# A change to a kernel

A Trainium2 kernel in raw Bass. Each change is traced through the code before it is run; then its result is given, and at the end why.

## The inputs

From the reference program:

~~~python
D_MODEL = 1024
BATCH = 1
SEQ = 256
DEPTH = 2
HEAD_DIM = 64
ROPE_DIM = HEAD_DIM // 4
ROPE_THETA = 500000.0
NORM_EPS = 1e-6
Q_BLOCK = 128
SCALE = HEAD_DIM ** -0.5
NEG = -1e30
FORCE = 1e9
NSA_HEADS = 5
CMP_BLOCK = 32
CMP_STRIDE = 16
CMP_HIDDEN = 128
SLC_BLOCK = 64
SLC_TOPN = 16
WIN = 512
DSA_HEADS = 5
IDX_HEADS = 8
IDX_DIM = 32
IDX_ROPE_DIM = IDX_DIM // 4
DSA_TOPK_MAX = 256
DIL_PAIRS = ((128, 1), (512, 4), (2048, 16))
DIL_HEADS_PER_GROUP = 2
DIL_HEADS = len(DIL_PAIRS) * DIL_HEADS_PER_GROUP
DIL_KEYS = DIL_PAIRS[0][0] // DIL_PAIRS[0][1] + 1
D_MIX = (NSA_HEADS + DSA_HEADS + DIL_HEADS) * HEAD_DIM
D_FF = 2816
CONV_WIDTH = 3
IN_SPLITS = (
    NSA_HEADS * HEAD_DIM,
    HEAD_DIM, HEAD_DIM,
    HEAD_DIM, HEAD_DIM,
    HEAD_DIM, HEAD_DIM,
    3 * NSA_HEADS,
    DSA_HEADS * HEAD_DIM, HEAD_DIM, HEAD_DIM,
    IDX_HEADS * IDX_DIM, IDX_DIM, IDX_HEADS,
    DIL_HEADS * HEAD_DIM, DIL_HEADS * HEAD_DIM, DIL_HEADS * HEAD_DIM,
)
DEPTH_2 = 1
def setup_inputs(seed=0):
    out = dict(first_inputs(seed))
    for name, value in second_inputs(seed + 1).items():
        if name != "x":
            out[name + "_2"] = value
    return out
def setup_inputs(seed=0):
    import zlib
    import numpy as np
    out = dict(_drawn_inputs(seed))
    spreads = {}
    factors = {'cmp_pos': 4.847,
     'conv_b': 3.905,
     'lru_b_a_2': 64.0,
     'lru_b_x_2': 52.181,
     'hgrn_norm_2': 3.982,
     'lru_conv_b_2': 4.097}
    for name, (base, spread) in spreads.items():
        noise = np.random.default_rng([zlib.crc32(name.encode()), seed]).standard_normal(out[name].shape)
        drawn = base * np.exp(spread * noise) if base else spread * noise
        out[name] = jnp.asarray(drawn.astype(out[name].dtype))
    for name, factor in factors.items():
        out[name] = (out[name] * factor).astype(out[name].dtype)
    return out
~~~

## The kernel

This version passes the check below. Parts that the changes do not touch are left out, as marked.

~~~python
from contextlib import ExitStack
from itertools import zip_longest
import numpy as np
import concourse.bass as bass
from concourse import mybir
F32 = mybir.dt.float32
F32R = mybir.dt.float32r
BF16 = mybir.dt.bfloat16
ALU = mybir.AluOpType
ACT = mybir.ActivationFunctionType
AX = mybir.AxisListType
D = 1024
# ... lines 13 to 15 left out
NEG = -1e30
CH = 2048
RAW = 4
SPL = 3
AHEAD = SPL - 1
PIECE = 256
FIRST = 136
# ... lines 23 to 29 stand in the diff
def second_layout():
    at, n = {}, 0
    for name, w in (("lp", 8), ("lcw", 8), ("lcb", 2), ("psc", 2),
                    ("scw", 6), ("hn", 256), ("wa", 256), ("wx", 256), ("pw", 256), ("rcnt", 512), ("reset", 256)):
        at[name] = (n, w)
        n += w
    return at, n
def param_layout():
    at, n = {"ident": (0, 128), "n10": (128, 8)}, FIRST
# ... lines 39 to 46 left out
        n += w
    return at, n
def gates_of(first, half):
    if first:
        return () if half else (0, 1, 2, 3)
    return (2 * half, 2 * half + 1)
def stream_plan():
# ... lines 54 to 63 stand in the diff
            if j:
                plan.append(("d", l, "down", j - 1, 0, CH))
        plan.append(("d", l, "down", 10, 0, CH))
    plan += [("t", 2, "tok", 0, k, CH) for k in range(2)]
    plan += [("f", 2, "in", j, 0, CH) for j in (4, 3, 0, 1, 2, 7, 8, 9)]
    for k in BRANCHES:
        for half in range(2):
            plan += [("t", 2, "gate", k, q, CH) for q in gates_of(k == BRANCHES[0], half)]
            if k != BRANCHES[0]:
                plan.append(("b", 2, "branch", k, half, CH // 2))
            elif not half:
                plan.append(("b", 2, "branch", k, 0, CH))
    plan += [("t", 2, "out", n, k, CH) for k in range(2) for n in range(2)]
    for j in range(16):
        plan.append(("f", 2, "up", j, 0, CH))
# ... lines 79 to 100 left out
    def wait_ge(self, sem, value):
        if self.seen.get(sem.name, 0) < value:
            self.e.wait_ge(sem, value)
            self.seen[sem.name] = value
# ... lines 105 to 109 left out
def program(nc, wst, prm, msk, prm2, gains, lvl, x, out):
    ctx = ExitStack()
    with ctx:
        def sb(name, shape, dt=F32):
# ... lines 114 to 116 left out
        plan = stream_plan()
        tile_at = {entry[1:5]: m for m, entry in enumerate(plan)}
# ... lines 119 to 122 left out
        whi = sb("whi", [128, SPL, CH], F32R)
        wlo = sb("wlo", [128, SPL, CH], F32R)
# ... lines 125 to 127 left out
        hh, hl = hb2[:, :, 0, :], hb2[:, :, 1, :]
# ... lines 129 to 133 left out
        PQ = sb("PQ", [128, 2 * PCOLS + 22 * L])
        P = PQ[:, 0:2 * PCOLS].rearrange("p (t c) -> p t c", t=2)
        QT = PQ[:, 2 * PCOLS:].rearrange("p (j q) -> p j q", q=L)
        gb = sb("gb", [128, D])
        rl = sb("rl", [128, 2, 512])
# ... lines 139 to 147 left out
        PB = [ctx.enter_context(nc.psum_tensor(f"pb{i}", [128, 512], F32)) for i in range(8)]
# ... lines 149 to 154 left out
        ident = par("ident")
# ... lines 156 to 176 left out
        norm_of = {n: nscr[i % 2] for i, n in enumerate(
# ... lines 178 to 225 left out
        def mixed_at(b):
            if b < 2:
                return gh[:, b, :, :], gl[:, b, :, :]
            return hh[:, 2 * b:2 * b + 2, :], hl[:, 2 * b:2 * b + 2, :]
# ... lines 230 to 233 left out
        def branch_summed(n, half, t):
            m = branch_tile(n, half)
            if n == 0 and not (half and t):
                return half_used, (m, half, t)
            return (used if t else half_used), (m,)
        def branch_bank(n, half, t):
            return t + (2 if n else 2 * half)
        MERGEB = ((4, 5), (0, 1))
# ... lines 242 to 254 stand in the diff
            VQ, "lo_v x_new mean_sq hl_done proj1 roped qk_v zeroed pos_done scored cmp_v maxed normed selected "
                "mix_hl pt_v dve ff_sum ff_conv ff_glu gl_done level_w picked b_used divisor")
        lo_g, powed, zero_g, roped_g, ones_set, pool = pool_all = signals(GQ, "lo_g powed zero_g roped_g ones_set pool")
        every = [*pe_all, *act_all, *dve_all, *pool_all]
        s_raw = [sem(f"s_raw{i}") for i in range(RAW)]
        s_xh = [sem("s_x0"), sem("s_x1")]
        s_prm, s_msk, s_out, s_prm2, s_lvl, s_gb = (sem(n) for n in ("s_prm", "s_msk", "s_out", "s_prm2", "s_lvl", "s_gb"))
        s_first, s_half = sem("s_first"), sem("s_half")
        def is_raw(m):
            return plan[m][0] == "raw"
# ... lines 265 to 268 left out
        def on_pool(m):
            _, l, name, j, _, _ = plan[m]
            if l < 2:
                return name == "out" and (j or plan[m][4]) or name == "in" and j in (2, 3, 5)
            if name == "gate":
                n = BRANCHES.index(j)
                return n == 1 or (plan[m][4] > 0 if n == 0 else plan[m][4] % 2 == 0)
            return name == "branch" or name == "out" and j == 0 or name == "tok" and plan[m][4] == 1
        def lo_of(m):
            return lo_g if on_pool(m) else lo_v
        def split_slot(m):
            return nth[m] % SPL
# ... lines 281 to 291 stand in the diff
        def tiles_before(m):
            return m + AHEAD + RAW
        R, SW, KB, KD, CT = 0, 9, 11, 12, 18
        IQ, IK, KCV, U = 15, 17, 18, 6
        def full(slot, c, scale=1.0):
            return (c, 128, scale, [(slot, 0, 0, 128)])
        turn_pairs = {
# ... lines 299 to 387 left out
        def tensor_program(e):
            q = TQ
            free = [None] * 8
            def bank_free(b):
                if free[b] is not None:
                    q.wait_ge(*free[b])
            def weights_ready(m):
                q.wait_ge(*hi[m])
                q.wait_ge(*lo_of(m)[m])
            def keep_warm(n, bank):
                q.wait_ge(*dve["warm"])
                bank_free(bank)
                for i in range(n):
                    mm = e.matmul(PB[bank][:, :], PT[:, 1, 0:128], PT[:, 1, :], start=True, stop=True)
                mm.then_inc(*warm_mm())
            def turn_half(n, h, *ts):
                q.wait_ge(s_first, 16)
                for t in ts:
                    q.wait_ge(*stream_ready(n, t, h))
                    for i in range(4):
# ... lines 408 to 410 left out
                        k = 4 * h + i
                        mm = e.transpose(PB[b][:, i % 2 * L + t * 128:i % 2 * L + t * 128 + 128],
                                         X[:, t, k * 128:k * 128 + 128], ident)
                        if t and i % 2:
                            mm.then_inc(*turned(n, 2 * h + i // 2))
                            free[b] = hl_done[n, k]
# ... lines 417 to 423 stand in the diff
                for k in ks:
                    high, low = source(k0 + k)
                    if not high_first:
                        q.wait_ge(*ready[k0 + k])
                    else:
                        q.wait_ge(*high_first[(k0 + k) // 2])
                    e.matmul(o, high[:, s], wh[:, k, :], start=first and k == 0, stop=False)
                    mm = e.matmul(o, high[:, s], wl[:, k, :], start=False, stop=False)
                    if not high_first:
                        mm = e.matmul(o, low[:, s], wh[:, k, :], start=False, stop=last and k == 3)
                if between:
                    between()
                for k in range(4) if high_first else ():
                    q.wait_ge(*ready[k0 + k])
                    mm = e.matmul(o, source(k0 + k)[1][:, s], wh[:, k, :], start=False, stop=last and k == 3)
                if ks[-1] == 3:
                    mm.then_inc(*(used(m) if t else half_used(m)))
            def weights_high_first(m, bank, k0, first, pieces, ready, between=None):
                wh, wl = (w.rearrange("p (k c) -> p k c", k=4) for w in parts(m))
# ... lines 443 to 455 left out
                mm.then_inc(*half_used(m))
# ... lines 457 to 459 left out
            def features(m, bank, j, k0, k1, ready):
                wh, wl = (w.rearrange("p (k c) -> p k c", k=8) for w in parts(m))
# ... lines 462 to 471 left out
                if k1 == 8:
                    mm.then_inc(*(used(m) if j else half_used(m)))
            def features_high_first(m, bank, ready, high):
                wh, wl = (w.rearrange("p (k c) -> p k c", k=8) for w in parts(m))
# ... lines 476 to 485 left out
                mm.then_inc(*half_used(m))
# ... lines 487 to 489 left out
            def wide_features(m, bank, j, k0, k1, ready):
                wh, wl = (w.rearrange("p (k c) -> p k c", k=8) for w in parts(m))
# ... lines 492 to 501 left out
                if k1 == 8:
# ... lines 503 to 505 left out
                    mm.then_inc(*(used(m) if j else half_used(m)))
            def wide_by_k(m, banks, ready):
                wh, wl = (w.rearrange("p (k c) -> p k c", k=8) for w in parts(m))
# ... lines 509 to 511 left out
                for k in range(8):
                    q.wait_ge(*ready[k])
                    for low in ((False, True) if k < 7 else (True, False)):
                        for j in range(2):
# ... lines 516 to 518 left out
                            else:
                                mm = e.matmul(PB[b][:, :], wh[:, k, s], hb2[:, k, :, :].rearrange("p i q -> p (i q)"),
                                              start=k == 0, stop=k == 7)
                                if k == 7:
                                    mm.then_inc(*(used(m) if j else half_used(m)))
            def wide(m, banks, ready):
                wh, wl = (w.rearrange("p (k c) -> p k c", k=8) for w in parts(m))
                for j in range(2):
                    s = slice(j * 128, j * 128 + 128)
                    both, high = PB[banks[j]][:, :], PB[banks[j]][:, 0:L]
                    if j == 0:
                        q.wait_ge(*hi[m])
# ... lines 531 to 540 left out
                    mm.then_inc(*(used(m) if j else half_used(m)))
            def down(m, j, last):
                wh, wl = (w.rearrange("p (k c) -> p k c", k=2) for w in parts(m))
# ... lines 544 to 548 left out
                for t in range(2):
# ... lines 550 to 558 left out
                    mm.then_inc(*(used(m) if t else half_used(m)))
            def down_quarter(l, t, n):
                j = LAST_DOWN[l]
                m = tile_at[l, "down", j, 0]
                wh, wl = (w.rearrange("p (k c) -> p k c", k=2) for w in parts(m))
# ... lines 564 to 570 left out
                mm.then_inc(*(used(m) if t and n else half_used(m, t, n)))
                if l < 2:
                    free[DOWNB[t, n]] = x_new[("down", l), t, n]
            def spread_scales(n, bank):
# ... lines 575 to 577 left out
                for t in range(2):
                    q.wait_ge(*diag[n, t])
# ... lines 580 to 582 left out
            def layer(l):
# ... lines 584 to 592 left out
                def evicted(b):
                    q.wait_ge(*proj(l, b, 0))
                    q.wait_ge(*proj(l, b, 1))
                def transposed(first, last):
                    for n in range(first, last + 1):
# ... lines 598 to 602 left out
                        mm.then_inc(*mm_qk(l, n))
# ... lines 604 to 618 left out
                def compress():
# ... lines 620 to 622 left out
                    for c in range(2):
# ... lines 624 to 630 left out
                        mm.then_inc(*mm_cmp(m))
# ... lines 632 to 685 left out
            def attention(l, transposed, evicted):
# ... lines 687 to 712 left out
                def scores(p):
# ... lines 714 to 726 left out
                    for products in zip_longest(*(score_products(j) for j in js)):
                        for j, product in zip(js, products):
                            if product:
                                o, query, key, last = product
                                mm = e.matmul(o, query, key, start=False, stop=last)
                                if last:
                                    mm.then_inc(*mm_score(l, j))
                    for j in js:
                        free[j % 2] = exped[l, j]
                def turned(p):
                    for j in halves_of(p):
# ... lines 738 to 742 left out
                        mm.then_inc(*mm_pt(l, j))
# ... lines 744 to 758 left out
                def values(p, *banks):
# ... lines 760 to 770 left out
                    mm.then_inc(*mm_val(l, p))
                def hidden_turned():
# ... lines 773 to 777 left out
                    mm.then_inc(*mm_kv(l, "hidden"))
                def keys_and_values():
# ... lines 780 to 783 left out
                    e.matmul(PB[4][0:80, 384:448], h5, w2p[:, 64:128], start=True, stop=True).then_inc(*mm_kv(l, "kv"))
                    free[4] = cmp_v[l, "vbd"]
                def compressed_scores():
# ... lines 787 to 794 left out
                    mm.then_inc(*mm_cs(l))
                    free[5] = cmp_v[l, "scores"]
                def compressed_turned():
                    q.wait_ge(*cmp_v[l, "softmax"])
                    bank_free(5)
                    for t in range(2):
                        mm = e.transpose(PB[5][0:80, 128 * t:128 * t + 128], ce[:, 80 * t:80 * t + 80], ident)
                    mm.then_inc(*mm_ce(l))
# ... lines 803 to 825 stand in the diff
                part(2, 0, 0)
                part(2, 0, 1)
                hidden_turned()
                scores(0)
                part(2, 1, 0)
                keys_and_values()
                part(2, 1, 1, (0, 1))
# ... lines 833 to 835 left out
                turned(0)
# ... lines 837 to 839 left out
                turned(1)
# ... lines 841 to 846 left out
                q.wait_ge(*ce_turned[l])
# ... lines 848 to 852 left out
                turned(3)
                scores(4)
                part(3, 1, 1)
                values(3)
                scores(5)
                turned(4)
                scores(6)
                evicted(3)
                q.wait_ge(*roped_g[l, "qc"])
                transposed(11, 12)
                values(4, 6)
                turned(5)
                scores(7)
                values(5)
                turned(6)
# ... lines 868 to 874 stand in the diff
                out_half(0, 0, 1)
# ... lines 876 to 882 stand in the diff
                values(9)
                out_half(1, 0, 1)
                free[4], free[5], free[6], free[7] = (mix_hl[l, b] for b in range(4))
                out_half(0, 1, 0)
                out_half(0, 1, 1)
                out_half(1, 1, 0)
                turn_half(("n2", l), 0, 0, 1)
                out_half(1, 1, 1)
                for b, bank in OUTB.items():
                    free[bank] = x_new[("out", l), b[0], b[1]]
                turn_half(("n2", l), 1, 0)
            def second_block():
                n = ("mp", 2)
                raw_high, raw_low = [hh_done[n, b] for b in range(4)], [hl_done[n, k] for k in range(8)]
                high, mp = [hh_done["in", b] for b in range(4)], [hl_done["in", k] for k in range(8)]
# ... lines 898 to 912 left out
                def proj(j, bank, drained):
                    by_features(tile_at[2, "in", j, 0], bank, mp)
                    free[bank] = drained
# ... lines 916 to 963 left out
                def scan_turned():
# ... lines 965 to 971 left out
                    mm.then_inc(*mm_small("scan turned"))
# ... lines 973 to 1007 left out
                def branch(n, half):
                    m = branch_tile(n, half)
                    c = 0 if n else 1024 * half
                    wh, wl = (w[:, c:c + 1024].rearrange("p (k c) -> p k c", k=2) for w in parts(m))
# ... lines 1012 to 1077 left out
        def scalar_program(e):
# ... lines 1079 to 1089 left out
            def square_half(n, h):
                ss = norm_of[n][:, 0:4]
                for t in range(2):
                    q.wait_ge(*stream_ready(n, t, h))
                    e.activation(squared(n, t, h), X[:, t, 512 * h:512 * h + 512], ACT.Square,
                                 scale=1.0 / 32, accum_out=ss[:, 2 * t + h:2 * t + h + 1]).then_inc(*squares(n, t, h))
            def high_half(n, h, gain):
                q.wait_ge(*((s_first if n == ("n1", 0) else s_prm), 16))
                for b in (2 * h, 2 * h + 1):
                    q.wait_ge(*turned[n, b])
                    for i in range(2):
                        k = 2 * b + i
                        a = e.activation(hh[:, k, :], PB[TURNB[n[0]][h][b % 2]][:, i * L:i * L + L], ACT.Copy,
                                         scale=gain[:, k:k + 1])
                    a.then_inc(*hh_done(n, b))
            def diagonal(n):
                for t in range(2):
                    q.wait_ge(*powed[n, t])
                    e.activation(PT[:, 0, 128 * t:128 * t + 128], ident, ACT.Copy,
                                 scale=norm_of[n][:, 6 + t:7 + t]).then_inc(*diag(n, t))
            def layer(l):
                def project(b, t, bank):
                    c0, w = BLOCKS[b]
                    q.wait_ge(*(used if t else half_used)[tile_at[l, "in", b, 1]])
                    q.wait_ge(*powed[("n1", l), t])
                    e.activation(P[:, t, c0:c0 + w], PB[bank][:, 0:w], ACT.Copy,
                                 scale=norm_of["n1", l][:, 6 + t:7 + t]).then_inc(*proj0(l, b, t))
                def transposed(n):
                    b = PAIRB[n]
                    q.wait_ge(*mm_qk[l, n])
                    for i, (c, w, scale, copies) in enumerate(turn_pairs[n]):
                        for slot, r0, r1, rows in copies:
                            a = e.activation(QT[r1:r1 + rows, slot, :], PB[b][r0:r0 + rows, i * L:i * L + L], ACT.Copy,
                                             scale=scale)
                    a.then_inc(*qk_a(l, n))
                def indexer(t):
                    n = 128 * (t + 1)
                    q.wait_ge(*mm_idx[l, t])
                    for h in range(4):
                        if h >= 2:
                            q.wait_ge(*scored[l, t, h - 2])
                        elif t == 0:
                            q.wait_ge(*scored[l, 1, h + 2])
                        e.activation(rl[:, h % 2, 0:2 * n], PB[4 + h][:, 0:2 * n], ACT.Relu,
                                     scale=0.0625).then_inc(*relu(l, t, h))
                if l == 0:
                    high_half(("n1", 0), 0, par("n10"))
                    for c in range(0, CH, 1024):
                        q.wait_ge(*(landed(0) if c else (s_half, 16)))
                        e.activation(whi[:, 0, c:c + 1024], raw[:, 0, c:c + 1024],
                                     ACT.Copy).then_inc(*(hi(0) if c else hi("first")))
# ... lines 1141 to 1152 left out
                for t in range(2):
                    q.wait_ge(*proj(l, 0, t))
                e.activation(gs, P[:, :, C_G:C_G + 15], ACT.Exp, scale=-1.0).then_inc(*gate_exp(l))
# ... lines 1156 to 1177 left out
                if l == 0:
                    e.activation(lam6[0], par("lam"), ACT.Abs).then_inc(*act())
                    q.wait_ge(*q.prev)
                    e.activation(lam6[1], lam6[0], ACT.Exp, scale=-1.0).then_inc(*act("lam"))
                for j in range(11):
                    ahead(l, "up", j, 0)
                    for i in range(2):
                        q.wait_ge(*(used if i else half_used)[tile_at[l, "up", j, 0]])
                        if j:
                            q.wait_ge(*ff_conv[l, j - 1])
                        e.activation(ua[:, i, :], PB[i][:, L:2 * L], ACT.Copy).then_inc(*ff_low(l, j, i))
# ... lines 1189 to 1198 left out
                    for i in range(2):
                        q.wait_ge(*(used if i else half_used)[tile_at[l, "up", 11 + j, 0]])
                        e.activation(uu[:, i, :], PB[2 + i][:, L:2 * L], ACT.Copy).then_inc(*ff_low(l, j, 2 + i))
# ... lines 1202 to 1204 left out
                    e.activation(th[:, :, :], cc[:, :, :], ACT.Tanh, scale=0.5).then_inc(*ff_tanh(l, j))
                    q.wait_ge(*ff_glu[l, j])
                    if j >= 2:
                        q.wait_ge(*used[tile_at[l, "down", j - 2, 0]])
                    e.activation(gh[:, j % 2, :, :], th[:, :, :], ACT.Copy).then_inc(*gh_done(tile_at[l, "down", j, 0]))
                ahead(l, "down", 9, 0)
            def attention(l, transposed, project):
                def weights(p, i=None):
                    for j in halves_of(p) if i is None else halves_of(p)[i:i + 1]:
# ... lines 1214 to 1216 left out
                        if p >= 3:
                            q.wait_ge(*mm_pt[l, end_of(p - 3)])
                        if k == DI and t == 0:
                            c = segment(k, hs[0], t)[0]
                            e.activation(weights_at(j)[:, 0:3 * n], PB[b][:, 0:3 * n], ACT.Exp, bias=nm[:, c:c + 1],
                                         accum_out=den[:, c:c + 1]).then_inc(*exped(l, j))
# ... lines 1223 to 1226 left out
                        a.then_inc(*exped(l, j))
# ... lines 1228 to 1237 left out
                def turned(p):
                    for j in halves_of(p):
# ... lines 1240 to 1242 left out
                        q.wait_ge(*mm_pt[l, j])
                        if p >= 2:
                            q.wait_ge(*mm_val[l, p - 2])
                        e.activation(turned_at(j)[:, 0:n], PB[2 + j % 2][:, 0:n], ACT.Copy).then_inc(*pt_a(l, j))
# ... lines 1247 to 1259 left out
                def mixed(b):
                    q.wait_ge(*mm_val[l, 5 if b < 2 else LAST])
                    e.activation(mixed_at(b)[0], PB[4 + b][:, :].rearrange("p (k q) -> p k q", k=2),
                                 ACT.Copy).then_inc(*mix_hh(l, b))
                ahead(l, "in", 2, 0)
                q.wait_ge(*cmp_v[l, "gelu in"])
                e.activation(h3, h2, ACT.Tanh, scale=float(np.sqrt(2.0 / np.pi))).then_inc(*tanh_h(l))
# ... lines 1267 to 1272 left out
                e.activation(ce, ce, ACT.Exp, scale=-1.0).then_inc(*act(l, "ce"))
# ... lines 1274 to 1279 left out
                q.wait_ge(*mm_ce[l])
                e.activation(QT[0:80, CT, :], PB[5][0:80, 0:256], ACT.Copy).then_inc(*ce_turned(l))
# ... lines 1282 to 1285 left out
                turned(2)
                turned(3)
# ... lines 1288 to 1291 left out
                turned(4)
                weights(5, 1)
                transposed(11)
                weights(6)
                ahead(l, "in", 3, 1)
                turned(5)
                weights(7)
                mixed(0)
# ... lines 1300 to 1307 stand in the diff
                ahead(l, "out", 0, 0)
                shared()
                weights(9)
                turned(7)
                turned(8)
                ahead(l, "out", 1, 0)
                turned(9)
                mixed(2)
                mixed(3)
            def post_square(n, t, c, done):
                q.wait_ge(*done(t, c))
                e.activation(E[:, 2 * t + c, :], PB[DOWNB[t, c]][:, :], ACT.Square, scale=1.0 / 32,
                             accum_out=norm_of[n][:, 2 * t + c:2 * t + c + 1]).then_inc(*squares(n, t, c))
            def keep_y(n, src):
                if n >= 2:
                    q.wait_ge(*used[branch_tile(n - 2, 1)])
                e.activation(gh[:, n % 2, :, :], src, ACT.Copy).then_inc(*gh_done("y", n))
            def second_block():
# ... lines 1326 to 1334 left out
                for b in range(4):
                    q.wait_ge(*dve["scaled", b])
                    q.wait_ge(*used[tile_at[2, "tok", 0, b // 2]])
                    e.activation(hh[:, 2 * b:2 * b + 2, :], scaled[:, 2 * b:2 * b + 2, :], ACT.Copy).then_inc(*hh_done("in", b))
                ahead(2, "in", 4, 0)
                for t in range(2):
                    q.wait_ge(*used[tile_at[2, "tok", 0, 1]])
                    e.activation(vt[:, t, :], PB[4 + t][:, 0:256], ACT.Copy, scale=norm_of[n][:, 6 + t:7 + t])
                    q.wait_ge(*dve["half scales"])
                    e.activation(g1[:, t, :], PB[4 + t][:, 256:512], ACT.Tanh,
                                 scale=norm_of[n][:, t:t + 1]).then_inc(*act("tokens", t))
                def scan_branch():
                    ab, l1 = dd
                    q.wait_ge(*used[tile_at[2, "in", 4, 0]])
                    e.activation(ab, halves(6), ACT.Abs).then_inc(*act())
                    q.wait_ge(*q.prev)
                    e.activation(l1, ab, ACT.Exp, scale=-1.0).then_inc(*act())
# ... lines 1352 to 1356 left out
                    q.wait_ge(*used[tile_at[2, "in", 3, 0]])
                    e.activation(qs, halves(7), ACT.Copy).then_inc(*act("q"))
# ... lines 1359 to 1370 left out
                    for f in range(2):
                        q.wait_ge(*mm_small["between", f])
                        e.activation(sc[:, f, :], PB[4 + f][:, 0:256], ACT.Copy).then_inc(*act("between", f))
# ... lines 1374 to 1380 left out
                    q.wait_ge(*mm_small["scan turned"])
# ... lines 1382 to 1390 left out
                q.wait_ge(*used[tile_at[2, "in", 0, 0]])
                for f in range(2):
                    a = e.activation(xc[:, f, :], PB[0][:, 256 * f:256 * f + 256], ACT.Identity,
                                     scale=lcw[:, 4 * f + 3:4 * f + 4], bias=lcb[:, f:f + 1])
                a.then_inc(*act("xc"))
                ahead(2, "in", 1, 0)
                q.wait_ge(*used[tile_at[2, "in", 1, 0]])
# ... lines 1398 to 1401 left out
                e.activation(th[:, :, :], th[:, :, :], ACT.Tanh, scale=float(np.sqrt(2.0 / np.pi))).then_inc(*act("gelu"))
                q.wait_ge(*used[tile_at[2, "in", 2, 0]])
                e.activation(xp, halves(2), ACT.Copy).then_inc(*act("pool in"))
# ... lines 1405 to 1417 left out
                q.wait_ge(*used[tile_at[2, "in", 8, 0]])
                e.activation(pr, halves(0), ACT.Copy).then_inc(*act("conv in"))
# ... lines 1420 to 1426 left out
                e.activation(xc, xc, ACT.Sqrt, scale=-1.0).then_inc(*act("lru root"))
# ... lines 1428 to 1430 left out
                def merged_high(half):
                    for b in (2 * half, 2 * half + 1):
                        q.wait_ge(*mm_small["merged", b])
                        e.activation(merged_at(b)[0], halves(MERGEB[half][b % 2]), ACT.Copy,
                                     scale=0.5).then_inc(*hh_done("merged", b))
                going = True
                for n, k in enumerate(BRANCHES):
                    for half in range(2):
                        for qq in gates_of(n == 0, half):
# ... lines 1440 to 1442 left out
                            if n == 0 and qq == 0:
                                q.wait_ge(*mm_small["pool"])
                                q.wait_ge(*dve["pool diff"])
                                for f in range(2):
                                    a = e.activation(s4[:, f, :], PB[6][:, 256 * f:256 * f + 256], ACT.Copy,
                                                     scale=psc[:, f:f + 1])
# ... lines 1449 to 1453 left out
                            for t in range(2) if qq % 2 else ():
                                q.wait_ge(*(used if t else half_used)[tile_at[2, "gate", k, qq]])
                                if n >= 2:
                                    q.wait_ge(*(b_used[0, qq // 2, t] if n == 2 else b_used[1, qq // 2, t, "sum"]))
                                e.activation(GT[:, n % 2, t, 512 * (qq // 2):512 * (qq // 2) + 512],
                                             PB[gate_bank(n, qq // 2, t)][:, :], ACT.Tanh,
                                             scale=0.5).then_inc(*gated(n, qq // 2, t))
# ... lines 1461 to 1480 left out
                for j in range(16):
# ... lines 1482 to 1487 left out
                    if j >= 2:
                        q.wait_ge(*used[tile_at[2, "down", j - 2, 0]])
# ... lines 1490 to 1501 left out
        def vector_program(e):
# ... lines 1503 to 1578 left out
            def layer(l):
                def project(b, bank):
                    c0, w = BLOCKS[b]
                    q.wait_ge(*used[tile_at[l, "in", b, 1]])
                    q.wait_ge(*powed[("n1", l), 1])
                    e.tensor_scalar(P[:, 1, c0:c0 + w], PB[bank][:, 0:w], norm_of["n1", l][:, 7:8], None,
                                    ALU.mult).then_inc(*proj1(l, b))
# ... lines 1586 to 1593 left out
                def indexer(t):
                    n = 128 * (t + 1)
                    for h in range(4):
                        q.wait_ge(*relu[l, t, h])
                        for i in range(2):
# ... lines 1599 to 1606 left out
                            v.then_inc(*(scored(l, t, h) if i else dve()))
# ... lines 1608 to 1631 left out
                if l == 0:
# ... lines 1633 to 1637 left out
                    v.then_inc(*dve("squares"))
                    q.wait_ge(s_first, 16)
                    low_half(n1, 0, par("n10"))
                    for c in range(0, CH, 1024):
                        q.wait_ge(*(hi[0] if c else hi["first"]))
# ... lines 1643 to 1647 left out
                    q.wait_ge(*dve["squares"])
                    for t in range(2):
                        q.wait_ge(*squares[n1, t, 1])
# ... lines 1651 to 1663 left out
                q.wait_ge(*proj(l, 0, 0))
                q.wait_ge(*proj(l, 0, 1))
# ... lines 1666 to 1670 left out
                q.wait_ge(*gate_exp[l])
# ... lines 1672 to 1693 left out
                q.wait_ge(*mm_qk[l, 5])
                for t in range(2):
                    q.wait_ge(*proj(l, 1, t))
# ... lines 1697 to 1701 left out
                q.wait_ge(*mm_cmp[tile_at[l, "c", 1, 0]])
                e.tensor_copy(hidden, PB[4][:, 0:256]).then_inc(*cmp_v(l, "hidden"))
                selection(1, 0, 2)
                def gelu_in():
                    hp = PB[4][:, 256:288]
                    q.wait_ge(*mm_kv[l, "hidden"])
# ... lines 1708 to 1712 left out
                def gelu():
                    q.wait_ge(*tanh_h[l])
# ... lines 1715 to 1721 left out
                def compressed():
                    q.wait_ge(*dve[l, "kcm"])
                    q.wait_ge(*mm_kv[l, "kv"])
# ... lines 1725 to 1729 left out
                def compressed_scores():
                    q.wait_ge(*mm_cs[l])
# ... lines 1732 to 1750 left out
                highest, divided, shares, turned, mixed = attention(l)
# ... lines 1752 to 1777 left out
                turned(4)
                divided(5, 0)
                highest(6)
                divided(5, 1)
                transposed(12)
                divided(6)
                turned(5)
                highest(7)
                ahead(l, "in", 3, 1)
# ... lines 1787 to 1798 stand in the diff
                divided(9)
                turned(8)
                turned(9)
                mixed(2)
                mixed(3)
                n2 = ("n2", l)
                ahead(l, "out", 0, 1)
# ... lines 1806 to 1814 left out
                for j in range(11):
# ... lines 1816 to 1849 left out
                    if l and j == 4:
                        q.wait_ge(s_gb, 16)
                        e.tensor_tensor(gain_sq, gb[:, :], gb[:, :], ALU.mult).then_inc(*dve("gain squares"))
                        e.tensor_tensor(par("gf"), par("gf"), par("mp"), ALU.mult).then_inc(*dve("gains"))
                ahead(l, "down", 9, 0)
            def attention(l):
                def highest(p):
                    for j in halves_of(p):
                        k, t, hs = jobs[j]
                        b, n, ns = j % 2, 128 * (t + 1), len(segments(j))
                        q.wait_ge(*mm_score[l, j])
# ... lines 1861 to 1867 left out
                def divided(p, i=None):
                    for j in halves_of(p) if i is None else halves_of(p)[i:i + 1]:
# ... lines 1870 to 1875 left out
                        q.wait_ge(*exped[l, j])
# ... lines 1877 to 1892 left out
                def shares():
# ... lines 1894 to 1897 left out
                    for i in range(2):
# ... lines 1899 to 1901 left out
                        q.wait_ge(*exped[l, 2 * THIRD + i])
# ... lines 1903 to 1915 left out
                def mixed(b):
                    high, low = mixed_at(b)
                    q.wait_ge(*mix_hh[l, b])
                    e.tensor_tensor(low, PB[4 + b][:, :].rearrange("p (k q) -> p k q", k=2), high.bitcast(F32),
                                    ALU.subtract).then_inc(*mix_hl(l, b))
                def turned(p):
                    for j in halves_of(p):
                        n = len(segments(j)) * (jobs[j][1] + 1) * 128
                        if pt_done(j) is pt_v:
                            q.wait_ge(*mm_pt[l, j])
                            q.wait_ge(*mm_val[l, p - 2])
                            e.tensor_copy(turned_at(j)[:, 0:n], PB[2 + j % 2][:, 0:n]).then_inc(*pt_v(l, j))
                return highest, divided, shares, turned, mixed
            def post_gain(n, t, c, gain_at):
                q.wait_ge(*squares[n, t, c])
# ... lines 1931 to 1944 left out
            def second_block():
                n, gain = ("mp", 2), par("gf")
                z, zf = norm_of[n], norm_of["final"]
                def weighted_square(t, h):
                    q.wait_ge(*squares[n, t, h])
                    q.wait_ge(*dve["gain squares"])
# ... lines 1951 to 2272 left out
                for t in range(2):
                    post_gain("post2", t, 0, 48)
                    q.wait_ge(*squares["post2", t, 1])
# ... lines 2276 to 2287 left out
        def pool_program(e):
            q = GQ
            def split(m):
# ... lines 2291 to 2293 left out
                q.wait_ge(*hi[m])
                if slot_before(m) is not None:
                    q.wait_ge(*used[slot_before(m)])
# ... lines 2297 to 2313 left out
            for l in range(2):
                root(("n1", l))
                m = ahead_to(m, l, "in", 2, 1)
                for t in range(2):
                    q.wait_ge(*proj(l, 2, t))
# ... lines 2319 to 2321 left out
                for t in range(2):
                    q.wait_ge(*proj(l, 3, t))
                rope(e, q, rt_g, pool, roped_g(l, "qc"), C_QC + 256, 8, 64, 8, "cosh", "sinh")
                m = ahead_to(m, l, "out", 1, 1)
                q.wait_ge(*mm_val[l, LAST])
# ... lines 2327 to 2348 left out
        def sync_program(e):
# ... lines 2350 to 2353 left out
            def load(m):
                w = plan[m][5]
                if m >= RAW:
                    if is_raw(m - RAW):
                        q.wait_ge(*mm_cmp[m - RAW])
                    else:
                        q.wait_ge(*hi[m - RAW])
# ... lines 2361 to 2364 left out
            e.dma_start(raw[:, 0, 0:CH // 2], wst[0, :, 0:CH // 2]).then_inc(s_half, 16)
            e.dma_start(raw[:, 0, CH // 2:CH], wst[0, :, CH // 2:CH]).then_inc(s_raw[0], 16)
# ... lines 2367 to 2420 left out
def lay_weights(inputs, plan):
# ... lines 2422 to 2426 left out
    res = np.zeros((len(plan), 128, CH), np.float32)
    mixed = np.r_[0:320, 384:640, 320:384, 640:1024]
    wp = []
    for l in range(2):
# ... lines 2431 to 2435 left out
            else:
                a[:, n:n + len(c)] = w_in[l][:, c]
                n += len(c)
        assert n == PCOLS
        wp.append(a)
    for m, (_, l, name, j, k, w) in enumerate(plan):
# ... lines 2442 to 2450 stand in the diff
            s = w_out[l][mixed][512 * k:512 * k + 512, 512 * j:512 * j + 512].reshape(4, 128, 512)
        elif name == "up":
            s = w_up[l][:, 256 * j:256 * j + 256].reshape(8, 128, 256)
        elif name == "down":
            s = w_down[l][256 * j:256 * j + 256].reshape(2, 128, 1024)
        res[m, :, 0:w] = s.transpose(1, 0, 2).reshape(128, w)
    return res
def lay_params(inputs):
    at, n = param_layout()
    p = np.zeros((128, n), np.float32)
    def put(name, a):
        c, w = at[name]
        a = np.asarray(a)
        p[:a.shape[0], c:c + w] = a
# ... lines 2465 to 2544 left out
~~~

## The check

Each version is built for the chip and then run in the instruction-level simulator with its race detector on. The run must end, and the outputs must be finite and agree with the reference within bounds. A version can fail by a data race, a semaphore race, a deadlock, NaN or inf, wrong values, a read of memory that it has not written, or a refusal by the build. The simulator fills memory that was never written with NaN and refuses most reads of bytes that still belong to an earlier tile. The race detector takes semaphore waits and drains, with what follows from them, as order. Queue order serves between TensorE's matmuls and transposes, except in the row-tile case below; on another engine it does not order a compute instruction's write after an earlier compute instruction's read, whatever the distance. It also counts as data races, when nothing orders them, two engines on one PSUM bank and 32-partition quadrant, reads included; two matmuls from different row tiles of one tiling mode into one bank and quadrant; and two Pool instructions in which different Q7 cores both read or both write the same 16 partitions, the cores being counted from each operand's start partition. A wait on an engine's compute instruction covers its earlier compute instructions. Most reads of SBUF or PSUM bytes last written under another tensor's name are refused, padding included.

## Change 1, to the kernel above

~~~diff
--- before.py
+++ after.py
@@ -23,7 +23,7 @@
 PCOLS = 2624
 BRANCHES = (3, 1, 0, 2)
 LEVELS = (1, 2, 4, 8, 16, 32, 64)
-BLOCKS = [(0, 512), (512, 512), (1024, 512), (1536, 512), (2048, 512), (2560, 64)]
+BLOCKS = [(0, 512), (512, 512), (1024, 512), (1536, 512), (2048, 320), (2368, 256)]
 C_IQ, C_IK, C_IW, C_G, C_KC, C_VC, C_KB = 0, 256, 288, 296, 312, 376, 440
 C_QA, C_KS, C_KW, C_QB, C_QC, C_KD = 512, 832, 896, 960, 1280, 1664
 C_VS, C_VW, C_VB, C_VD = 2048, 2112, 2176, 2240
@@ -54,10 +54,10 @@
     plan = []
     for l in range(2):
         for b in (0, 1, 4, 2, 3):
-            plan += [("t", l, "in", b, 0, CH), ("t", l, "in", b, 1, CH)]
+            plan += [("t", l, "in", b, k, 4 * BLOCKS[b][1]) for k in range(2)]
             if b == 4:
                 plan += [("raw", l, "c", 0, 0, CH), ("raw", l, "c", 1, 0, CH)]
-        plan.append(("t", l, "in", 5, 0, 512))
+        plan.append(("t", l, "in", 5, 0, 8 * BLOCKS[5][1]))
         plan += [("t", l, "out", n, k, CH) for k in range(2) for n in range(2)]
         for j in range(11):
             plan += [("f", l, "up", j, 0, CH), ("f", l, "up", 11 + j, 0, CH)]
@@ -242,13 +242,13 @@
         TQ, SQ, VQ, GQ, DQ = (Queue() for _ in range(5))
         def signals(owner, names):
             return [Signal(owner, sem(n)) for n in names.split()]
-        (warm_mm, half_used, used, turned, mm_qk, mm_idx, mm_cmp, mm_kv, mm_cs, mm_score, mm_pt, mm_val, mm_last, mm_ce,
+        (warm_mm, half_used, used, turned, mm_qk, mm_idx, mm_cmp, mm_kv, mm_cs, mm_score, mm_pt, mm_val, mm_ce,
          mm_small, mm_level, spread) = pe_all = signals(
-            TQ, "warm_mm half_used used turned mm_qk mm_idx mm_cmp mm_kv mm_cs mm_score mm_pt mm_val mm_last mm_ce "
+            TQ, "warm_mm half_used used turned mm_qk mm_idx mm_cmp mm_kv mm_cs mm_score mm_pt mm_val mm_ce "
                 "mm_small mm_level spread")
-        (hi, squares, diag, hh_done, proj0, qk_a, gate_exp, relu, tanh_h, exped, pt_a, last_v, ce_turned, mix_hh, act,
+        (hi, squares, diag, hh_done, proj0, qk_a, gate_exp, relu, tanh_h, exped, pt_a, ce_turned, mix_hh, act,
          ff_low, ff_cc, ff_tanh, gh_done, gated, normed_a) = act_all = signals(
-            SQ, "hi squares diag hh_done proj0 qk_a gate_exp relu tanh_h exped pt_a last_v ce_turned mix_hh act "
+            SQ, "hi squares diag hh_done proj0 qk_a gate_exp relu tanh_h exped pt_a ce_turned mix_hh act "
                 "ff_low ff_cc ff_tanh gh_done gated normed_a")
         (lo_v, x_new, mean_sq, hl_done, proj1, roped, qk_v, zeroed, pos_done, scored, cmp_v, maxed, normed, selected,
          mix_hl, pt_v, dve, ff_sum, ff_conv, ff_glu, gl_done, level_w, picked, b_used, divisor) = dve_all = signals(
@@ -281,11 +281,12 @@
         def slot_before(m):
             return order[nth[m] - SPL] if nth[m] >= SPL else None
         def proj(l, b, t):
-            if t and b not in (2, 3):
+            if t and b not in (2, 3, 5):
                 return proj1[l, b]
             return proj0[l, b, t]
         def parts(m):
-            return whi[:, split_slot(m), :], wlo[:, split_slot(m), :]
+            w = plan[m][5]
+            return whi[:, split_slot(m), 0:w], wlo[:, split_slot(m), 0:w]
         def two_on(*tile):
             n = nth[tile_at[tile]] + AHEAD
             return order[n] if n < len(order) else None
@@ -417,7 +418,7 @@
             def tokens_half(m, t, bank, k0, first, last, ready, high_first=None, between=None,
                             source=lambda k: (hh[:, k, :], hl[:, k, :]), ks=(0, 1, 2, 3)):
                 wh, wl = (w.rearrange("p (k c) -> p k c", k=4) for w in parts(m))
-                s, o = slice(t * 128, t * 128 + 128), PB[bank][:, :]
+                s, o = slice(t * 128, t * 128 + 128), PB[bank][:, 0:wh.shape[2]]
                 weights_ready(m)
                 if first:
                     bank_free(bank)
@@ -803,23 +804,18 @@
                     free[5] = ce_turned[l]
                 def last_values():
                     m = tile_at[l, "in", 5, 0]
-                    wh, wl = (w[:, 0:512].rearrange("p (k c) -> p k c", k=8) for w in parts(m))
+                    wh, wl = (w.rearrange("p (k c) -> p k c", k=8) for w in parts(m))
                     weights_ready(m)
                     bank_free(7)
-                    o = PB[7][0:64, 0:256]
-                    for k in range(8):
-                        q.wait_ge(*n1[k])
-                        e.matmul(o, wh[:, k, :], hh[:, k, :], start=k == 0, stop=False)
-                        e.matmul(o, wh[:, k, :], hl[:, k, :], start=False, stop=False)
-                        mm = e.matmul(o, wl[:, k, :], hh[:, k, :], start=False, stop=k == 7)
+                    for t in range(2):
+                        s, o = slice(128 * t, 128 * t + 128), PB[7][:, 256 * t:256 * t + 256]
+                        for k in range(8):
+                            q.wait_ge(*n1[k])
+                            e.matmul(o, hh[:, k, s], wh[:, k, :], start=k == 0, stop=False)
+                            e.matmul(o, hh[:, k, s], wl[:, k, :], start=False, stop=False)
+                            mm = e.matmul(o, hl[:, k, s], wh[:, k, :], start=False, stop=k == 7)
                     mm.then_inc(*used(m))
-                def last_values_turned():
-                    q.wait_ge(*last_v[l])
-                    for t in range(2):
-                        mm = e.transpose(PB[7][:, 256 + 64 * t:320 + 64 * t], rl[0:64, 0, 128 * t:128 * t + 128],
-                                         ident[0:64, 0:64])
-                    mm.then_inc(*mm_last(l))
-                    free[7] = dve[l, "last values"]
+                    free[7] = proj(l, 5, 1)
                 def out_half(n, k, t):
                     tokens_half(tile_at[l, "out", n, k], t, OUTB[t, n], 4 * k, k == 0, k == 1, mix,
                                 source=lambda f: tuple(v[:, f % 2, :] for v in mixed_at(f // 2)))
@@ -868,7 +864,6 @@
                 free[4], free[5] = mix_hl[l, 0], mix_hl[l, 1]
                 last_values()
                 scores(8)
-                last_values_turned()
                 out_half(0, 0, 0)
                 values(6)
                 scores(9)
@@ -876,7 +871,7 @@
                 turned(7)
                 out_half(1, 0, 0)
                 turned(8)
-                q.wait_ge(*dve[l, "last values"])
+                evicted(5)
                 values(7, 7)
                 turned(9)
                 values(8)
@@ -1300,8 +1295,10 @@
                 mixed(1)
                 turned(6)
                 q.wait_ge(*used[tile_at[l, "in", 5, 0]])
-                q.wait_ge(*scored[l, 0, 3])
-                e.activation(rl[0:64, 0, 0:256], PB[7][0:64, 0:256], ACT.Copy).then_inc(*last_v(l))
+                c0, w = BLOCKS[5]
+                for t in range(2):
+                    e.activation(P[:, t, c0:c0 + w], PB[7][:, w * t:w * t + w], ACT.Copy,
+                                 scale=norm_of["n1", l][:, 6 + t:7 + t]).then_inc(*proj0(l, 5, t))
                 ahead(l, "in", 5, 0)
                 weights(8)
                 shares()
@@ -1787,12 +1784,6 @@
                 mixed(0)
                 mixed(1)
                 highest(8)
-                c0, w = BLOCKS[5]
-                q.wait_ge(*mm_last[l])
-                for t in range(2):
-                    v = e.tensor_scalar(P[:, t, c0:c0 + w], PB[7][:, 256 + 64 * t:320 + 64 * t],
-                                        norm_of[n1][:, 6 + t:7 + t], None, ALU.mult)
-                v.then_inc(*dve(l, "last values"))
                 shares()
                 highest(9)
                 turned(7)
@@ -2442,9 +2433,11 @@
         if l == 2:
             s = second_weights(inputs, name, j, k)
         elif name == "in" and j < 5:
-            s = wp[l][512 * k:512 * k + 512, 512 * j:512 * j + 512].reshape(4, 128, 512)
+            c, n = BLOCKS[j]
+            s = wp[l][512 * k:512 * k + 512, c:c + n].reshape(4, 128, n)
         elif name == "in":
-            s = wp[l][:, 2560:2624].reshape(8, 128, 64)
+            c, n = BLOCKS[j]
+            s = wp[l][:, c:c + n].reshape(8, 128, n)
         elif name == "c":
             s = cw1[l, j].reshape(16, 128, 128)
         elif name == "out":
~~~

### Trace

1. Hunks in order.
 - BLOCKS: block 4 becomes columns 2048..2367 (320), block 5 becomes 2368..2623 (256).
 - stream_plan: "in" tiles get width `4 * BLOCKS[b][1]`, block 5 gets `8 * BLOCKS[5][1]`.
 - Signals: `mm_last` and `last_v` go.
 - `proj`: block 5 with t=1 maps to `proj0`. `parts`: slices by the tile's width.
 - `tokens_half`: output narrows to `wh.shape[2]`.
 - `last_values`: activations become stationary, outputs are two 256-column halves of bank 7; the transposes go; `free[7] = proj(l, 5, 1)`.
 - Tensor queue: call removed, wait becomes `evicted(5)`.
 - Scalar queue: two scaled copies from bank 7 into P replace the copy to `rl`.
 - Vector queue: the two block-5 scalings go.
 - lay_weights: slices by BLOCKS.

2. Do the widths agree everywhere? Block 0: 4·512 = 2048 = CH. Block 4: 4·320 = 1280. Block 5: 8·256 = 2048. 2368+256 = 2624 = PCOLS, so coverage is complete with no overlap. Host side: `reshape(4, 128, 320)` transposed and flattened is 1280 per row; `reshape(8, 128, 256)` gives 2048; both match `res[m, :, 0:w]`. The rebinding of `n` comes after `assert n == PCOLS` and does not disturb it. Tile count and order in the plan are unchanged, so slots and semaphores keep their numbering.

3. Does the narrower `parts` break another user? Only entries narrower than CH matter. Branch tiles with n≥1 are CH//2, and `branch` takes `c = 0 if n`, so 0:1024 fits. For n=0 the entry is CH, and c=1024 is in range. The "up" tiles (k=8), "down" (k=2) and "out" (k=4) are all CH. In `tokens_half`, "out" gives 2048/4 = 512 columns, as earlier; block 4 gives 320, matching `PB[bank][:, 0:w]` in both `project` functions. The raw/hi/lo splitting bodies and the caller of block 4 in `layer` are left out; the splitting of the high parts already served widths 512, 1024 and 2048. Nothing printed pins them to fixed widths.

4. Does the arithmetic of the new `last_values` hold? For t=0: k=0 has start=True, then 23 products accumulate into bank 7 columns 0..255, stop at k=7. For t=1: k=0 with start=True clears the written-bits of the whole bank on all four quadrants. Could that destroy the t=0 half? The Trainium skill's PSUM page says the bits are cleared, not data, and the t=0 group has issued its final product by then; nothing further accumulates there. Both halves stay right. Within t=1, columns 256..511 have clear bits after the first product's region clear and are overwritten, then added to. Operands: stationary 128×128, moving 128×256, output 128 partitions inside one 2 KiB bank, the pattern `tokens_half` uses. Three products hi·hi, hi·lo, lo·hi are kept, with token on the output partition, so no transpose is needed.

5. Is the evicted layout right? The scalar copy writes `P[:, t, 2368:2624]` from `PB[7][:, 256*t:256*t+256]`, scale `norm_of["n1", l][:, 6 + t:7 + t]`. The removed vector code used that same scale. Who orders the scale? `project` on the scalar queue waits on `powed[("n1", l), t]` earlier, for both t since blocks 2 and 3 with t=1 are its own. The source is ready: `q.wait_ge(*used[tile_at[l, "in", 5, 0]])` is met by the last product of t=1, and matmuls complete in program order.

6. Block 5 now holds dilated values 2368..2623, not just the last head. Does an earlier `values` read them before `evicted(5)`? C_VD = 2240, six heads of 64: heads 0 and 1 lie in 2240..2367, block 4; heads 2..5 lie in block 5. Previously the wait covered only head 5, so heads 2..4 now arrive later. `mixed_at(b)` with `PB[4 + b]` holds four heads per bank, and the row order `r_[0:320, 384:640, 320:384, 640:1024]` puts the dilated heads in positions 10..15. Bank 7 holds 12..15, exactly dilated heads 2..5. The first `values` naming bank 7 is `values(7, 7)`; `values(4, 6)` first claims bank 6. So `values(6)` can finish only positions up to 11, whose values are in block 4. `evicted(5)` stands directly before `values(7, 7)` and waits on both t. The body of `values` is left out, but bank assignment settles this.

7. Bank 7 conflicts: between `used(m)` and `evicted(5)` the tensor queue runs `scores(8)`, `out_half(0, 0, 0)`, `values(6)`, `scores(9)`, `turned(7)`, `out_half(1, 0, 0)`, `turned(8)`. Scores free `j % 2`, banks 0 and 1; turned weights are read from `PB[2 + j % 2]`; bank 7 was equally occupied over this stretch by the removed vector reads. OUTB itself is left out, yet its members are unchanged. The scalar reads are ended by `evicted(5)` before bank 7 is rewritten.

8. Writes into P columns 2368..2559 move from early to late. Could a reader of older bytes still be running? Earlier readers belong to the previous layer's `values`; the scalar queue waited on `mm_val[l, LAST]` in `mixed(2)` and `mixed(3)`. Any aliased feed-forward use precedes the block 0 to 4 projections already made into the same tensor. Afterwards, readers follow `evicted(5)`.

9. Removed waits. `scored[l, 0, 3]` guarded `rl`, which the scalar queue no longer writes there. Does layer 1's `indexer(1)` lose its cover, since h=0 and 1 wait on no earlier `scored`? The queue waits on `ff_glu[l, j]` at the end of layer 0, a later vector instruction, and that covers the earlier ones. `dve[l, "last values"]` is replaced by `proj0` in both places seen. The vector queue loses only `mm_last`. The reuse of the n1 scratch comes behind `x_new`, which depends on products after `evicted(5)`, so the new scalar read is ordered as well.

10. Deadlock? The scalar copies need `used` of block 5, issued before `scores(8)`; the tensor wait needs the copies, which precede `weights(8)`. `scores(8)` needs only earlier exponentials. The pool split of block 5 is longer, but its waits are unchanged. `proj0(l, 5, t)` is incremented once per t, in one queue's order, and `proj` looks up that same key, so no wait goes unanswered.

11. No fault was found. The riskiest access is the late P write for dilated heads 2..5, read by `values(7, 7)`; `evicted(5)` closes it through `proj0[l, 5, 0]` and `proj0[l, 5, 1]`. What remains is the unseen splitting code at width 1280 and the unseen body of `values`. The forecast is a pass.

Verdict before the run: it passes the check (chance of passing: 86 in 100).

### Result

The version passed the check. It also gave the right result on a Trainium2 chip.

## Why change 1 passed

A near version failed with a data race:

~~~text
PsumBankConflict: PSUM bank conflict (core 0): DVE READ(pb7) and the earlier Activation READ(pb7) both use PSUM bank 7, partitions 0-31, and nothing orders them: the earlier instruction is Activation instruction #114 and engine DVE is only synchronized with Activation instructions through #112.
Prior Instruction I-6491 : ACT Activation wait:S[used]>=11 out=[dt.float32@PQ_set+2368:[[10880, 128], [1, 256]]] in=[dt.float32@pb7_set:[[512, 128], [1, 256]], 0, dt.float32@sm_set+14:[[1152, 128], [1, 1]], 0] func=ActivationFunctionType.Copy  update:S[proj0]++1
[cut]
~~~

From that version to this one:

~~~diff
--- before.py
+++ after.py
@@ -282,5 +282,5 @@
             return order[nth[m] - SPL] if nth[m] >= SPL else None
         def proj(l, b, t):
-            if t and b not in (2, 3):
+            if t and b not in (2, 3, 5):
                 return proj1[l, b]
             return proj0[l, b, t]
@@ -816,5 +816,5 @@
                             mm = e.matmul(o, hl[:, k, s], wh[:, k, :], start=False, stop=k == 7)
                     mm.then_inc(*used(m))
-                    free[7] = proj1[l, 5]
+                    free[7] = proj(l, 5, 1)
                 def out_half(n, k, t):
                     tokens_half(tile_at[l, "out", n, k], t, OUTB[t, n], 4 * k, k == 0, k == 1, mix,
@@ -872,6 +872,5 @@
                 out_half(1, 0, 0)
                 turned(8)
-                q.wait_ge(*proj0[l, 5, 0])
-                q.wait_ge(*proj1[l, 5])
+                evicted(5)
                 values(7, 7)
                 turned(9)
@@ -1298,6 +1297,7 @@
                 q.wait_ge(*used[tile_at[l, "in", 5, 0]])
                 c0, w = BLOCKS[5]
-                e.activation(P[:, 0, c0:c0 + w], PB[7][:, 0:w], ACT.Copy,
-                             scale=norm_of["n1", l][:, 6:7]).then_inc(*proj0(l, 5, 0))
+                for t in range(2):
+                    e.activation(P[:, t, c0:c0 + w], PB[7][:, w * t:w * t + w], ACT.Copy,
+                                 scale=norm_of["n1", l][:, 6 + t:7 + t]).then_inc(*proj0(l, 5, t))
                 ahead(l, "in", 5, 0)
                 weights(8)
@@ -1785,8 +1785,4 @@
                 mixed(1)
                 highest(8)
-                c0, w = BLOCKS[5]
-                q.wait_ge(*used[tile_at[l, "in", 5, 0]])
-                e.tensor_scalar(P[:, 1, c0:c0 + w], PB[7][:, 256:256 + w], norm_of[n1][:, 7:8], None,
-                                ALU.mult).then_inc(*proj1(l, 5))
                 shares()
                 highest(9)
~~~

The sharpest risk is bank 7. The new `last_values` leaves both token halves there, columns 0 to 255 and 256 to 511, and both must be copied into `P`. Here one engine copies them: the scalar loop `for t in range(2): e.activation(P[:, t, c0:c0 + w], PB[7][:, w * t:w * t + w], ...)`. TensorE returns to the bank only after `evicted(5)`, which the changed `proj` turns into two `proj0` waits.

The near version split the copies. ScalarE read `PB[7][:, 0:w]` and VectorE read `PB[7][:, 256:256 + w]`, each waiting only on `used` of the block-5 tile. Nothing ordered the two. The message names this: a DVE read of pb7 against Activation #114, waiting on `S[used]>=11` and writing `PQ_set+2368`, with DVE synchronized only through #112. Disjoint columns do not help.

The deciding rule stands in the message (bank 7, partitions 0-31) and on the Trainium skill's PSUM page: two engines may not access one bank and 32-partition quadrant together, read against read included. The page reports that pairing raising `PSUM_COLLISION` on trn2; the near version on a chip is not run. The kernel before the change was ordered by the scalar copy, then `last_v`, the transposes and `mm_last` before the vector read.

The trace in hindsight. The forecast was right. Step 5 comes nearest: both bank-7 copies sit on the scalar queue behind `used`. Step 7 then ends the occupancy at `evicted(5)`, yet it follows only the tensor queue and never asks whether a second engine reads bank 7, which is the risk the near version met.

One step is wrong in a detail. Step 7's list of what the tensor queue runs leaves out `out_half(0, 0, 1)`, which the printed code has between `scores(9)` and `turned(7)`; it writes a bank of the unprinted OUTB, as the two listed `out_half` calls do, and the pass bears out the step's conclusion. The counts hold: 4·320 = 1280, 8·256 = 2048, 24 products per token half, dilated heads 2 to 5 in block 5.

Steps 3 and 6 rested on left-out splitting code and the body of `values`; step 7 leaned on the unprinted OUTB, and step 8 on an unseen alias. The pass settles the doubts about width 1280 and `values` for this run.

To carry over. When a change leaves two results in one PSUM bank, list every engine that evicts them: two engines reading different columns of the same bank and quadrant still need a wait between them, or one engine must do both copies.
